# A change to a kernel

A Trainium2 kernel in Tile. Each change is traced through the code before it is run; then its result is given, and at the end why.

## The inputs

From the reference program:

~~~python
D_MODEL = 1024
BATCH = 1
SEQ = 256
DEPTH = 2
ATT_HEADS = 8
ATT_HEAD_DIM = 64
ATT_WIDTH = ATT_HEADS * ATT_HEAD_DIM
MOBA_BLOCK = 256
MOBA_TOPK = 3
MOBA_Q_CHUNK = 32
RET_HEADS = 4
RET_HEAD_DIM = 128
RET_WIDTH = RET_HEADS * RET_HEAD_DIM
RET_CHUNK = 128
ROPE_BASE = 10000.0
IN_PROJ_WIDTH = 3 * ATT_WIDTH + 4 * RET_WIDTH
D_FF = 2816
N_EXPERTS = 8
TOP_K = 2
EXPERT_D_FF = 2816
MOE_GROUP = 128
EPS = 1e-6
HEAD_DIM = 64
BLOCK_Q = 128
ROPE_THETA = 10000.0
GRID_W = 64
N_EVEN = (DEPTH + 1) // 2
N_ODD = DEPTH // 2
GMLP_GROUPS = 8
GMLP_GROUP_DIM = 64
GMLP_CHUNK = 128
GMLP_WIDTH = GMLP_GROUPS * GMLP_GROUP_DIM
DIFF_HEADS = 4
DIFF_D = 64
DIFF_V = 2 * DIFF_D
MLA_HEADS = 8
MLA_Q_RANK = 256
MLA_KV_RANK = 128
MLA_NOPE = 64
MLA_ROPE = 32
MLA_V = 64
GQA_Q_HEADS = 8
GQA_KV_HEADS = 2
GQA_GROUP = GQA_Q_HEADS // GQA_KV_HEADS
GQA_DIM = 64
EVEN_IN = 2 * GMLP_WIDTH + 2 * DIFF_HEADS * 2 * DIFF_D + DIFF_HEADS * DIFF_V
EVEN_OUT = GMLP_WIDTH + DIFF_HEADS * DIFF_V
def setup_inputs(seed=0):
    out = dict(first_inputs(seed))
    for name, value in second_inputs(seed + 1).items():
        if name != "x":
            out[name + "_2"] = value
    return out
def setup_inputs(seed=0):
    import zlib
    import numpy as np
    out = dict(_drawn_inputs(seed))
    spreads = {}
    factors = {'ret_out_g': 3.069,
     'ffn1_norm_2': 5.212,
     'ffn2_norm_2': 6.627,
     'ev_norm_2': 3.275,
     'ev_sgu_norm_2': 8.0,
     'ev_b_s_2': 7.55,
     'ev_q_norm_2': 8.0,
     'ev_k_norm_2': 8.0,
     'ev_lam_q1_2': 57.346,
     'ev_lam_k1_2': 56.753,
     'ev_lam_q2_2': 8.0,
     'ev_lam_k2_2': 5.119,
     'ev_sub_norm_2': 23.388,
     'od_norm_2': 8.0,
     'od_cq_norm_2': 8.0,
     'od_ckv_norm_2': 8.0,
     'od_mla_q_norm_2': 8.0,
     'od_mla_k_norm_2': 8.0,
     'od_gqa_q_norm_2': 8.0,
     'od_gqa_k_norm_2': 8.0}
    for name, (base, spread) in spreads.items():
        noise = np.random.default_rng([zlib.crc32(name.encode()), seed]).standard_normal(out[name].shape)
        drawn = base * np.exp(spread * noise) if base else spread * noise
        out[name] = __import__('jax').numpy.asarray(drawn.astype(out[name].dtype))
    for name, factor in factors.items():
        out[name] = (out[name] * factor).astype(out[name].dtype)
    return out
~~~

## The kernel

This version passes the check below. Parts that the changes do not touch are left out, as marked.

~~~python
import math
from contextlib import ExitStack
import numpy as np
import concourse.bass as bass
import concourse.tile as tile
from concourse import mybir
F32 = mybir.dt.float32
F32R = mybir.dt.float32r
I32 = mybir.dt.int32
U32 = mybir.dt.uint32
AF = mybir.ActivationFunctionType
ALU = mybir.AluOpType
AX = mybir.AxisListType
PSUM = bass.MemoryType.PSUM
P = 128
D = 1024
NKT = 8
DFF = 2816
NCH = DFF // 256
NFT = DFF // P
NE = 8
EPS = 1e-6
MAGIC = float(0x5F3759DF)
LAM_INIT = 0.8 - 0.6 * float(np.exp(-0.3 * 0))
class Block:
    def __init__(self, tc, a, es):
        self.tc, self.nc, self.a = tc, tc.nc, a
# ... lines 28 to 42 stand in the diff
        nc.scalar.activation(self.cs, craw, AF.Silu)
        self.ones = self.const("ones", [P, P])
        self.ident = self.const("ident", [P, P])
        self.x = [self.cp.tile([P, D], F32, name=f"x{t}") for t in range(2)]
    def const(self, name, shape, src=None, pool=None):
        t = (pool or self.cp).tile(shape, F32, name=f"c_{name}")
        self.nc.scalar.dma_start(t, self.a[name] if src is None else src)
        return t
    def bcast(self, name, src, n, pool):
# ... lines 52 to 65 stand in the diff
        self.nc.scalar.copy(h, src)
        self.nc.vector.tensor_sub(l, src, h.bitcast(F32))
    def mm3(self, out, lh, ll, rh, rl, start, stop):
        mm = self.nc.tensor.matmul
        mm(out, lh, rh, start=start, stop=False)
        mm(out, lh, rl, start=False, stop=False)
        mm(out, ll, rh, start=False, stop=stop)
    def rsqrt(self, ss, n, mean):
        nc = self.nc
        v, xh, y, d = (self.st.tile([P, n], F32, name=f"rs_{k}{n}", tag=f"rs_{k}{n}") for k in "vxyd")
        yi = self.st.tile([P, n], I32, name=f"rs_i{n}", tag=f"rs_i{n}")
        nc.vector.tensor_scalar(v, ss, 1.0 / mean, EPS, op0=ALU.mult, op1=ALU.add)
        nc.vector.tensor_scalar(yi, v.bitcast(I32), 1, None, op0=ALU.logical_shift_right)
        nc.vector.tensor_scalar(y.bitcast(I32), yi, -1.0, MAGIC, op0=ALU.mult, op1=ALU.add)
        nc.vector.tensor_scalar(xh, v, -0.5, None, op0=ALU.mult)
        for _ in range(3):
            if n == 1:
                nc.vector.scalar_tensor_tensor(d, y, xh, y, op0=ALU.mult, op1=ALU.mult)
            else:
                nc.vector.tensor_mul(d, y, y)
                nc.vector.tensor_mul(d, d, xh)
            nc.vector.scalar_tensor_tensor(y, d, 1.5, y, op0=ALU.add, op1=ALU.mult)
        return y
    def sumsq(self, src, n):
        s = self.st.tile([P, 1], F32, name="ss", tag="ss")
        junk = self.wk.tile([P, D], F32, name="junk", tag="junk", bufs=1)[:, :n]
        self.nc.scalar.activation(junk, src, AF.Square, accum_out=s)
        return s
    def group_rsqrt(self, src, groups, n):
        nc = self.nc
        sq = self.wk.tile([P, D], F32, name="junk", tag="junk", bufs=1)[:, :groups * n]
        nc.scalar.activation(sq.rearrange("p (g n) -> p g n", n=n), src, AF.Square)
        s = self.st.tile([P, groups], F32, name=f"gs{groups}", tag=f"gs{groups}")
        nc.vector.tensor_reduce(s, sq.rearrange("p (g n) -> p g n", n=n), AX.X, ALU.add)
        return self.rsqrt(s, groups, n)
    def transposed(self, src, n, out=None):
        p = self.pt.tile([P, 512], F32, name="pt", tag="pt")
        for j in range(n):
            self.nc.tensor.transpose(p[:, j * P:(j + 1) * P], src[:, j * P:(j + 1) * P], self.ident)
        return p[:, :n * P].rearrange("p (j n) -> p j n", n=P)
    def to_features(self, src, h, l, n, gain=None):
        nc = self.nc
        for g in range(0, n, 4):
            k = min(4, n - g)
            p = self.transposed(src[:, g * P:(g + k) * P], k)
            if gain is not None:
                t = self.wk.tile([P, 512], F32, name="tf", tag="tf")[:, :k * P].rearrange("p (j n) -> p j n", n=P)
                nc.vector.tensor_mul(t, p, gain[:, g:g + k].unsqueeze(2).to_broadcast([P, k, P]))
                p = t
            self.split(h[:, g:g + k], l[:, g:g + k], p)
    def features(self, t):
        return (self.hp.tile([P, NKT, P], F32R, name=f"hT{t}", tag=f"hT{t}"),
                self.hp.tile([P, NKT, P], F32R, name=f"lT{t}", tag=f"lT{t}"))
    def project(self, f, tiles, width=512, evac=None):
        for t in range(2):
            q = self.pa.tile([P, 512], F32, name="pa", tag="pa")[:, :width]
            per = NKT // len(tiles)
            for k in range(NKT):
                h, l = tiles[k // per]
                s = slice((k % per) * width, (k % per + 1) * width)
                self.mm3(q, f[t][0][:, k], f[t][1][:, k], h[:, s], l[:, s], k == 0, k == NKT - 1)
            evac(t, q)
    def out_product(self, f, src, nkt, evac, ts=(0, 1), hold=2):
        acc = {(t, c): self.pc.tile([P, 512], F32, name="acc", tag="pc") for t in ts for c in range(2)}
        n = nkt // 2
        held = []
        def part(i, t, w):
            for k in range(2):
                for c in range(2):
                    s = slice(k * D + c * 512, k * D + c * 512 + 512)
                    kt = 2 * i + k
                    self.mm3(acc[t, c], f[t][0][:, kt], f[t][1][:, kt], w[0][:, s], w[1][:, s], kt == 0, kt == nkt - 1)
        for i in range(n):
            w = self.weights(src[i])
            if i < n - hold:
                for t in ts:
                    part(i, t, w)
            else:
                held.append((i, w))
        for t in ts:
            for i, w in held:
# ... lines 147 to 159 stand in the diff
                g = self.wk.tile([P, 256], F32, name="g", tag="g")
                u = self.wk.tile([P, 256], F32, name="u", tag="u")
                if rstd is None:
                    nc.scalar.activation(g, q[:, :256], AF.Silu)
                    nc.vector.tensor_mul(u, g, q[:, 256:])
# ... lines 165 to 174 stand in the diff
    def softmax(self, s, n, kn, scale, pool, sums, mask=None):
        nc = self.nc
        e = pool.tile([P, 2, 256], F32, name="e", tag="e")[:, :n, :kn]
        m = self.st.tile([P, n], F32, name="mx", tag="mx")
        if mask is not None:
            nc.vector.scalar_tensor_tensor(e, s, scale, mask.unsqueeze(1).to_broadcast([P, n, kn]), op0=ALU.mult, op1=ALU.add)
            nc.vector.tensor_reduce(m, e, AX.X, ALU.max, negate=True)
            for j in range(n):
                nc.scalar.activation(e[:, j], e[:, j], AF.Exp, bias=m[:, j:j + 1], accum_out=sums[:, j:j + 1])
        else:
            nc.vector.tensor_reduce(m, s, AX.X, ALU.max, negate=True)
            nm = self.st.tile([P, n], F32, name="nm", tag="nm")
            nc.vector.tensor_scalar(nm, m, scale, None, op0=ALU.mult)
            for j in range(n):
                nc.scalar.activation(e[:, j], s[:, j], AF.Exp, bias=nm[:, j:j + 1], scale=scale, accum_out=sums[:, j:j + 1])
        return e
    def keys_first(self, e, n, kn, pool):
        nk = kn // P
        p = self.pt.tile([P, 512], F32, name="pt", tag="pt")
# ... lines 194 to 200 left out
    def rope(self, dst, src, tc_, ts_, heads, off, blocks, half, pool):
        nc = self.nc
        hd = off + blocks * 2 * half
        d3 = dst.rearrange("p (h d) -> p h d", h=heads)
        s3 = src.rearrange("p (h d) -> p h d", h=heads)
# ... lines 206 to 217 left out
    def gained_tables(self, cc, ss, gain, blocks, half, pool, name):
# ... lines 219 to 221 left out
        ts_ = pool.tile([P, 2, n], F32, name=f"ts_{name}")
        nc.vector.tensor_mul(tc_, cc, gain.unsqueeze(1).to_broadcast([P, 2, n]))
        for b in range(blocks):
            for i in range(2):
                a0, a1 = b * 2 * half + i * half, b * 2 * half + (1 - i) * half
# ... lines 227 to 260 stand in the diff
            self.credit -= 1
# ... lines 262 to 276 stand in the diff
            gm = gate()
            s = slice(c * 512, c * 512 + 512)
            m = self.wk.tile([P, 512], F32, name="tf", tag="tf")
            nc.vector.tensor_mul(m, p, gm[:, s])
            nc.vector.tensor_add(self.x[t][:, s], self.x[t][:, s], m)
        return evac
    def hybrid_mixer(self, l, f, gm, es):
        nc, tc, a = self.nc, self.tc, self.a
        mp = es.enter_context(tc.tile_pool(name=f"mix{l}", bufs=1))
        m2 = es.enter_context(tc.tile_pool(name=f"mixb{l}", bufs=2))
        rcc = self.const("ret_cc", [P, 2, P], pool=mp)
        rss = self.const("ret_ss", [P, 2, P], pool=mp)
        decay = self.const("decay", [P, 4, 384], pool=mp)
        mask = self.const("mask", [P, 256], pool=mp)
        gain = self.const("mix_g", [P, NKT], src=a["mix_g"][l], pool=mp)
        qT, kT, qrT, krT = (mp.tile([P, 4, 256], F32, name=f"{n}{l}") for n in ("qT", "kT", "qrT", "krT"))
        va, vr, gr = ([mp.tile([P, 512], F32, name=f"{n}{t}_{l}") for t in range(2)] for n in ("va", "vr", "gr"))
        om = [mp.tile([P, D], F32, name=f"om{t}_{l}") for t in range(2)]
        def to_T(dst):
            def evac(t, q):
                e = m2.tile([P, 512], F32, name="ev", tag="ev")
                nc.scalar.copy(e, q)
                nc.any.tensor_copy(dst[:, :, t * P:(t + 1) * P], self.transposed(e, 4))
            return evac
        def rotated(dst):
            def evac(t, q):
                e = m2.tile([P, 512], F32, name="ev", tag="ev")
                nc.scalar.copy(e, q)
                o = m2.tile([P, 512], F32, name="ro", tag="ro")
                self.rope(o, e, rcc[:, t], rss[:, t], 4, 0, 1, 64, m2)
                nc.any.tensor_copy(dst[:, :, t * P:(t + 1) * P], self.transposed(o, 4))
            return evac
        def keep(dst):
# ... lines 310 to 317 left out
        for t in range(2):
            kn = (t + 1) * P
            sums = self.st.tile([P, 8], F32, name="sums", tag="sums")
            o = self.pc.tile([P, 512], F32, name="acc", tag="pc")
            for g in range(2):
                s = [self.pc.tile([P, 512], F32, name="acc", tag="pc")[:, :2 * kn].rearrange("p (i k) -> p i k", i=2) for _ in range(2)]
# ... lines 324 to 340 left out
            nc.vector.tensor_scalar(oa, oa, r, None, op0=ALU.mult)
# ... lines 342 to 345 left out
        for h in range(4):
            p = self.pc.tile([P, 512], F32, name="acc", tag="pc")
            nc.tensor.matmul(p[:, :256], krT[:, h, :P], qrT[:, h, :], start=True, stop=True)
            nc.tensor.matmul(p[:, 256:384], krT[:, h, P:], qrT[:, h, P:], start=True, stop=True)
            s = m2.tile([P, 384], F32, name="sT", tag="sT", bufs=4)
            nc.vector.tensor_mul(s, p[:, :384], decay[:, h])
            sT.append(s)
        orr = []
        for t in range(2):
            o = self.pc.tile([P, 512], F32, name="acc", tag="pc")
            for h in range(4):
                c = slice(h * P, (h + 1) * P)
# ... lines 358 to 363 left out
            nc.scalar.copy(e, o)
# ... lines 365 to 367 left out
            orr.append(e)
        chunk(6, gate)
        mf = []
        for t in range(2):
            nc.vector.tensor_mul(om[t][:, 512:], orr[t], gr[t])
            mf.append(self.features(t))
# ... lines 374 to 415 stand in the diff
            iota = self.const("iota", [P, P], pool=mp)
            rw = self.const("router", [P, NKT, NE], pool=mp)
            hh = [mp.tile([P, D], F32R, name=f"hh{t}") for t in range(2)]
            hl = [mp.tile([P, D], F32R, name=f"hl{t}") for t in range(2)]
# ... lines 420 to 438 stand in the diff
                tile_ = lambda n, w, d=F32: mp.tile([P, w], d, name=f"{n}{t}")
                m8, i8, ix = tile_("m8", 8), tile_("i8", 8, U32), tile_("ix", 2)
                nc.vector.max(m8, lg[t])
                nc.vector.max_index(i8, m8, lg[t])
                nc.vector.tensor_copy(ix, i8[:, :2])
# ... lines 444 to 446 left out
                nc.vector.tensor_scalar(den, e2, 1.0, None, op0=ALU.add)
                nc.vector.reciprocal(den, den)
                nc.vector.tensor_mul(e2, e2, den)
                m1, m2, w = tile_("m1", 8), tile_("m2", 8), tile_("wt", 8)
                nc.vector.tensor_scalar(m1, iota[:, :NE], ix[:, 0:1], None, op0=ALU.is_equal)
                nc.vector.tensor_scalar(m2, iota[:, :NE], ix[:, 1:2], None, op0=ALU.is_equal)
                nc.vector.tensor_scalar(w, m1, den, None, op0=ALU.mult)
                nc.vector.scalar_tensor_tensor(w, m2, e2, w, op0=ALU.mult, op1=ALU.add)
                nc.vector.tensor_add(m1, m1, m2)
                mk.append(m1)
                wt.append(w)
            pos = []
            for t in range(2):
                q = self.pc.tile([P, 512], F32, name="acc", tag="pc")[:, :NE]
                if t == 1:
                    nc.tensor.matmul(q, self.ones, mk[0], start=True, stop=False)
                nc.tensor.matmul(q, tri, mk[t], start=t == 0, stop=True)
                o = mp.tile([P, NE], F32, name=f"off{t}")
                nc.vector.tensor_scalar(o, mk[t], -1000.0, 1000.0, op0=ALU.mult, op1=ALU.add)
                nc.vector.tensor_add(o, o, q)
                pos.append(o)
            q = self.pc.tile([P, 512], F32, name="acc", tag="pc")[:, :NE]
            for t in range(2):
                nc.tensor.matmul(q, self.ones, mk[t], start=t == 0, stop=t == 1)
            longest = mp.tile([P, 1], I32, name="longest")
            nc.vector.tensor_reduce(longest, q, AX.X, ALU.max)
            n_longest = nc.values_load(longest[0:1, 0:1], min_val=0, max_val=256,
                                       skip_runtime_bounds_check_because="an expert's list has no token twice, so its length is between 0 and 256")
            out = [mp.tile([P, D], F32, name=f"fo{t}") for t in range(2)]
            for t in range(2):
# ... lines 477 to 482 stand in the diff
                    o = m2.tile([P, P], F32R, name="oh", tag=f"oh{t}")
                    nc.vector.tensor_scalar(o, iota, at[t], None, op0=ALU.is_equal)
                    oh.append(o)
                p = self.pt.tile([P, 512], F32, name="pt", tag="pt")
                for t in range(2):
                    nc.tensor.transpose(p[:, t * P:(t + 1) * P], oh[t].bitcast(F32), self.ident)
# ... lines 489 to 502 stand in the diff
                yl = m2.tile([P, D], F32R, name="yl", tag="yl", bufs=1)
                def evac(t, c, p):
                    s = slice(c * 512, c * 512 + 512)
                    self.split(yh[:, s], yl[:, s], p)
                self.out_product({0: hid}, src, NFT, evac, ts=[0], hold=0)
                for t in range(2):
                    for c in range(2):
                        s = slice(c * 512, c * 512 + 512)
                        p = self.pc.tile([P, 512], F32, name="acc", tag="pc")
# ... lines 512 to 517 stand in the diff
                    for t in range(2):
                        at.append(m2.tile([P, 1], F32, name="at", tag=f"at{t}"))
                        nc.vector.tensor_scalar(at[t], pos[t][:, bass.ds(e, 1)], -float(P), None, op0=ALU.add)
                        w.append(m2.tile([P, 1], F32, name="wo", tag=f"wo{t}"))
                        nc.vector.tensor_copy(w[t], wt[t][:, bass.ds(e, 1)])
                    gu = a["moe_gu"][bass.ds(e, 1)].rearrange("a i p n -> (a i) p n")
# ... lines 524 to 539 stand in the diff
                    nc.vector.tensor_mul(out[t][:, s], out[t][:, s], self.mods[1, 5][:, s])
                    nc.vector.tensor_add(self.x[t][:, s], self.x[t][:, s], out[t][:, s])
    def final_norm(self):
        nc = self.nc
        with self.tc.tile_pool(name="fin", bufs=1) as pool:
            g = self.bcast("fin", self.a["final_norm_g"], D, pool)
            for t in range(2):
                r = self.rsqrt(self.sumsq(self.x[t], D), 1, D)
                for c in range(2):
                    s = slice(c * 512, c * 512 + 512)
                    nc.vector.scalar_tensor_tensor(self.x[t][:, s], self.x[t][:, s], r, g[:, s], op0=ALU.mult, op1=ALU.mult)
    def plain_norm(self, gain):
        f, r = [], []
        for t in range(2):
            f.append(self.features(t))
            self.to_features(self.x[t], *f[t], NKT, gain=gain)
            r.append(self.rsqrt(self.sumsq(self.x[t], D), 1, D))
        return f, r
    def gains(self, name, src, n=NKT):
        t = self.gp.tile([P, n], F32, name=f"g_{name}", tag=f"g{n}")
        self.nc.scalar.dma_start(t, src)
        return t
    def added(self, scale):
        def evac(t, c, p):
            s = slice(c * 512, c * 512 + 512)
            self.nc.vector.scalar_tensor_tensor(self.x[t][:, s], p, scale, self.x[t][:, s], op0=ALU.mult, op1=ALU.add)
        return evac
    def half_ffn(self, name, l):
# ... lines 568 to 574 stand in the diff
        r = self.group_rsqrt(src, groups, n)
        self.nc.vector.tensor_mul(d3, src.rearrange("p (g n) -> p g n", n=n), r.unsqueeze(2).to_broadcast([P, groups, n]))
    def even_mixer(self):
        nc, tc, a = self.nc, self.tc, self.a
        f, r = self.plain_norm(self.gains("ev", a["ev_norm"]))
        with ExitStack() as es:
            mp = es.enter_context(tc.tile_pool(name="ev", bufs=1))
            m2 = es.enter_context(tc.tile_pool(name="evb", bufs=2))
            gain = self.const("ev_out_g", [P, NKT], pool=mp)
            nc.vector.tensor_scalar(gain[:, 4:], gain[:, 4:], 1.0 - LAM_INIT, None, op0=ALU.mult)
            cc, ss = (self.const(f"dif_{n}", [P, 2, 64], pool=mp) for n in ("cc", "ss"))
            tabs = []
            for n in ("q", "k"):
                g = self.bcast(f"ev_{n}", a[f"ev_{n}_norm"], 64, mp)
                tabs.append(self.gained_tables(cc, ss, g, 1, 32, mp, f"ev_{n}"))
# ... lines 590 to 594 left out
            nc.vector.tensor_reduce(le, lp, AX.X, ALU.add)
# ... lines 596 to 598 left out
            nc.vector.tensor_scalar(nlam, nlam, -LAM_INIT, None, op0=ALU.add)
            sgu = self.bcast("sgu", a["ev_sgu_norm"], 512, mp)
            wsT = self.const("ev_wsT", [P, 8, P], pool=mp)
            bs = self.const("ev_bs", [P, 8], pool=mp)
            qT, kT = (mp.tile([P, 4, 256], F32, name=f"ev_{n}T") for n in "qk")
            v = [mp.tile([P, 512], F32, name=f"ev_v{t}") for t in range(2)]
            om = [mp.tile([P, D], F32, name=f"ev_om{t}") for t in range(2)]
# ... lines 606 to 620 left out
                o = self.pc.tile([P, 512], F32, name="acc", tag="pc")
                for g in range(2):
                    s = [self.pc.tile([P, 512], F32, name="acc", tag="pc").rearrange("p (i k) -> p i k", i=2) for _ in range(2)]
# ... lines 624 to 657 left out
                p = self.pc.tile([P, 512], F32, name="acc", tag="pc")
# ... lines 659 to 680 left out
    def odd_mixer(self):
        nc, tc, a = self.nc, self.tc, self.a
        f, r = self.plain_norm(self.gains("od", a["od_norm"]))
        with ExitStack() as es:
            mp = es.enter_context(tc.tile_pool(name="od", bufs=1))
            m2 = es.enter_context(tc.tile_pool(name="odb", bufs=2))
            cg = self.const("od_c_g", [P, 3], pool=mp)
            mcc, mss, acc, ass_ = (self.const(n, [P, 2, 32 if n[0] == "m" else 64], pool=mp) for n in ("mla_cc", "mla_ss", "ax_cc", "ax_ss"))
# ... lines 689 to 704 left out
            ch, cl = ([mp.tile([P, 3, P], F32R, name=f"od_c{n}{t}") for t in range(2)] for n in "hl")
            def first(t, q):
# ... lines 707 to 732 left out
                    p = self.pt.tile([P, 512], F32, name="pt", tag="pt")
# ... lines 734 to 750 left out
            for t in range(2):
                e = m2.tile([P, 768], F32, name="me", tag="me", bufs=1)
                e3 = e.rearrange("p (h d) -> p h d", d=96)
                for c in range(2):
                    q = self.pa.tile([P, 512], F32, name="pa", tag="pa")
                    s = slice(c * 512, c * 512 + 512)
                    self.mm3(q, ch[t][:, 2], cl[t][:, 2], ukv[0][:, s], ukv[1][:, s], True, True)
                    q3 = q.rearrange("p (h d) -> p h d", d=P)
                    nc.scalar.copy(e3[:, 4 * c:4 * c + 4, :64], q3[:, :, :64])
                    nc.scalar.copy(vc[t][:, c * 256:c * 256 + 256].rearrange("p (h d) -> p h d", d=64), q3[:, :, 64:])
                nc.vector.tensor_copy(e3[:, :, 64:], gv[t][:, P:].unsqueeze(1).to_broadcast([P, 8, 32]))
                heads96(e, mkT, mtab[1], t)
            self.project(f, [self.weights(a["od_w_in2"][j]) for j in range(2)], evac=second)
            for t in range(2):
                sums = self.st.tile([P, 8], F32, name="sums", tag="sums")
                o = self.pc.tile([P, 512], F32, name="acc", tag="pc")
                for g in range(4):
                    s = self.pc.tile([P, 512], F32, name="acc", tag="pc").rearrange("p (i k) -> p i k", i=2)
# ... lines 769 to 773 left out
            for t in range(2):
                sums = self.st.tile([P, 8], F32, name="sums", tag="sums")
                o = self.pc.tile([P, 512], F32, name="acc", tag="pc")
                for g in range(2):
                    s = [self.pc.tile([P, 512], F32, name="acc", tag="pc").rearrange("p (i k) -> p i k", i=2) for _ in range(2)]
                    for i in range(2):
                        for j in range(2):
                            b = slice(64 * j, 64 * j + 64)
                            nc.tensor.matmul(s[j][:, i], qT[b, 2 * g + i, t * P:(t + 1) * P], kT[b, 0, :], start=True, stop=True)
                    for j in range(2):
                        self.attend(t, s[j], 4 * j + 2 * g, 2, sums, 0.125, o, lambda h, k: gv[k][:, (h // 4) * 64:(h // 4) * 64 + 64], m2)
                self.normalized(om[t][:, 512:], o, sums)
            mf = []
            for t in range(2):
# ... lines 788 to 800 stand in the diff
        b = Block(tc, a, es)
        with ExitStack() as e1:
            b.modg = e1.enter_context(tc.tile_pool(name="modg", bufs=1))
# ... lines 804 to 809 stand in the diff
            for t in range(2):
                nc.sync.dma_start(b.x[t], a["x"][t])
            b.pump(99)
            b.first_mixer(0)
            if upto >= 1:
# ... lines 815 to 819 left out
            else:
                eab.close()
        b.gp = es.enter_context(tc.tile_pool(name="gains", bufs=2))
        steps = [b.final_norm, lambda: b.half_ffn("f1", 0), b.even_mixer, lambda: b.half_ffn("f2", 0),
                 lambda: b.half_ffn("f1", 1), b.odd_mixer, lambda: b.half_ffn("f2", 1)]
        for step in steps[:max(0, upto - 3)]:
            step()
        for t in range(2):
            nc.sync.dma_start(out[t], b.x[t])
def _rows(w, n=2):
    k, c = w.shape
    return np.ascontiguousarray(w.reshape(k // (n * P), n, P, c).transpose(0, 2, 1, 3).reshape(-1, P, n * c))
def _cols(w, width=512, per=4):
    k, c = w.shape
    w = w.reshape(k // (per * P), per, P, c // width, width)
    return np.ascontiguousarray(w.transpose(3, 0, 2, 1, 4).reshape(-1, P, per * width))
def _gate_up(g, u):
    k, f = g.shape
    return _cols(np.concatenate([g.reshape(k, f // 256, 256), u.reshape(k, f // 256, 256)], 2).reshape(k, 2 * f))
def _feat(v):
    return np.ascontiguousarray(v.reshape(-1, P).T)
def _constants():
    f = np.float32
    pos = np.arange(256, dtype=f)
# ... lines 844 to 848 left out
    def tok(v):
        return np.ascontiguousarray(v.reshape(2, P, -1).transpose(1, 0, 2).astype(f))
    c = {"ident": np.eye(P, dtype=f), "ones": np.ones((P, P), f)}
    c["tri"] = np.triu(np.ones((P, P), f), 1)
    c["iota"] = np.tile(np.arange(P, dtype=f), (P, 1))
    for name, (cc, ss) in {
        "ret": tables(pos, 64), "dif": tables(pos, 32), "mla": tables(pos, 16),
    }.items():
        c[f"{name}_cc"], c[f"{name}_ss"] = tok(cc), tok(ss)
    rc, rs = tables(pos // 64, 16)
    cc, cs = tables(pos % 64, 16)
    c["ax_cc"], c["ax_ss"] = tok(np.concatenate([rc, cc], 1)), tok(np.concatenate([rs, cs], 1))
# ... lines 861 to 867 left out
    c["decay"] = np.ascontiguousarray(dec.transpose(1, 0, 2).astype(f))
    return c
def _arrays(i):
    a = _constants()
    a["x"] = np.ascontiguousarray(i["x"].reshape(2, P, D))
# ... lines 873 to 880 stand in the diff
    a["w_in"] = np.stack([_cols(w[l]) for l in range(2)])
    a["w_out"] = np.stack([_rows(i["w_out"][l]) for l in range(2)])
    a["mix_g"] = np.stack([_feat(np.concatenate([i["att_out_g"][l], i["ret_out_g"][l]])) for l in range(2)])
    a["ffn_gu"] = _gate_up(i["ffn_w_gate"][0], i["ffn_w_up"][0])
    a["ffn_d"] = _rows(i["ffn_w_down"][0])
    a["router"] = np.ascontiguousarray(i["router_w"][0].reshape(NKT, P, NE).transpose(1, 0, 2))
    a["moe_gu"] = np.stack([_gate_up(i["moe_w_gate"][0, e], i["moe_w_up"][0, e]) for e in range(NE)])
    a["moe_d"] = np.stack([_rows(i["moe_w_down"][0, e]) for e in range(NE)])
    for n, m in (("f1", "ffn1"), ("f2", "ffn2")):
        gu, dn = i[f"{m}_w_gu_2"], i[f"{m}_w_down_2"]
        a[f"{n}_norm"] = np.stack([_feat(i[f"{m}_norm_2"][l]) for l in range(2)])
        a[f"{n}_gu"] = np.stack([_gate_up(gu[l][:, :DFF], gu[l][:, DFF:]) for l in range(2)])
        a[f"{n}_d"] = np.stack([_rows(dn[l]) for l in range(2)])
    a["ev_norm"] = _feat(i["ev_norm_2"][0])
    w = i["ev_w_in_2"][0].reshape(D, 5, 512)
    a["ev_w_in"] = _cols(w[:, [2, 3, 4, 1, 0]].reshape(D, 2560))
    a["ev_sgu_norm"] = i["ev_sgu_norm_2"].reshape(1, 512)
    a["ev_wsT"] = np.ascontiguousarray(i["ev_w_s_2"][0].transpose(2, 0, 1))
    a["ev_bs"] = np.ascontiguousarray(i["ev_b_s_2"][0].T)
    a["ev_q_norm"], a["ev_k_norm"] = i["ev_q_norm_2"], i["ev_k_norm_2"]
    a["ev_lam"] = np.concatenate([i[f"ev_lam_{n}_2"] for n in ("q1", "k1", "q2", "k2")], 1)
    a["ev_out_g"] = np.ascontiguousarray(np.concatenate([np.ones((P, 4), np.float32)] + [i["ev_sub_norm_2"].reshape(P, 1)] * 4, 1))
# ... lines 903 to 905 left out
    cq, ckv, kpe, gq, gk, gv = np.split(w, [256, 384, 416, 928, 1056], axis=1)
    a["od_w_in1"] = _cols(np.concatenate([cq, ckv, gk], 1))
    a["od_w_in2"] = _cols(gq.reshape(D, 8, 64)[:, [0, 4, 1, 5, 2, 6, 3, 7]].reshape(D, 512))
# ... lines 909 to 911 left out
    a["od_ukv"] = np.ascontiguousarray(i["od_w_ukv_2"][0])
# ... lines 913 to 932 left out
~~~

## The check

Each version is built for the chip and then run in the instruction-level simulator with its race detector on. The run must end, and the outputs must be finite and agree with the reference within bounds. A version can fail by a data race, a semaphore race, a deadlock, NaN or inf, wrong values, a read of memory that it has not written, or a refusal by the build. The simulator fills memory that was never written with NaN and refuses most reads of bytes that still belong to an earlier tile. Tile gives a tile its slot at its first write; tiles of one tag take their slots in the order in which the code first writes them, while other ready work may be reordered; a deadlock over slots is found when the kernel is built. The race detector takes semaphore waits and drains, with what follows from them, as order. Queue order serves between TensorE's matmuls and transposes, except in the row-tile case below; on another engine it does not order a compute instruction's write after an earlier compute instruction's read, whatever the distance. It also counts as data races, when nothing orders them, two engines on one PSUM bank and 32-partition quadrant, reads included; two matmuls from different row tiles of one tiling mode into one bank and quadrant; and two Pool instructions in which different Q7 cores both read or both write the same 16 partitions, the cores being counted from each operand's start partition. A wait on an engine's compute instruction covers its earlier compute instructions. Most reads of SBUF or PSUM bytes last written under another tensor's name are refused, padding included.

## Change 1, to the kernel above

~~~diff
--- before.py
+++ after.py
@@ -28,15 +28,14 @@
         nc = self.nc
         pool = lambda n, b, **k: es.enter_context(tc.tile_pool(name=n, bufs=b, **k))
         self.cp = pool("const", 1)
-        self.rawp = pool("raw", 3)
-        self.hip = pool("hi", 3)
-        self.lop = pool("lo", 3)
+        self.wp = (pool("raw", 3), pool("hi", 3), pool("lo", 3))
         self.hp = pool("ht", 1)
         self.wk = pool("wk", 2)
         self.st = pool("st", 4)
         self.pa = pool("pa", 2, space=PSUM)
         self.pt = pool("pt", 2, space=PSUM)
         self.pc = pool("pc", 4, space=PSUM)
+        self.rawx, self.n_raw = None, 0
         self.side, self.credit, self.rate = [], 0.0, 0.0
         craw = self.const("c", [P, NKT])
         self.cs = self.cp.tile([P, NKT], F32, name="cs")
@@ -52,14 +51,18 @@
         t = pool.tile([P, n], F32, name=f"b_{name}")
         self.nc.scalar.dma_start(t, src.partition_broadcast(P))
         return t
+    def raw(self):
+        self.n_raw += 1
+        pool = self.wp[0] if self.rawx is None or self.n_raw % 6 < 3 else self.rawx
+        return pool.tile([P, 2048], F32, name="raw", tag="raw")
     def weights(self, src, n=2048):
         nc = self.nc
         self.pump(self.rate)
-        r = self.rawp.tile([P, 2048], F32, name="raw", tag="raw")[:, :n]
+        r = self.raw()[:, :n]
         nc.sync.dma_start(r, src)
-        h = self.hip.tile([P, 2048], F32R, name="whi", tag="whi")[:, :n]
+        h = self.wp[1].tile([P, 2048], F32R, name="whi", tag="whi")[:, :n]
         nc.scalar.copy(h, r)
-        l = self.lop.tile([P, 2048], F32R, name="wlo", tag="wlo")[:, :n]
+        l = self.wp[2].tile([P, 2048], F32R, name="wlo", tag="wlo")[:, :n]
         nc.vector.tensor_sub(l, r, h.bitcast(F32))
         return h, l
     def split(self, h, l, src):
@@ -147,13 +150,21 @@
                 part(i, t, w)
             for c in range(2):
                 evac(t, c, acc[t, c])
-    def ffn_hidden(self, f, src, ts, hid, rstd=None, between=None):
-        nc = self.nc
+    def ffn_hidden(self, f, src, ts, hid, rstd=None, lazy=False, first=()):
+        nc = self.nc
+        late = []
+        def turn(m, t, u):
+            p = self.transposed(u, 2)
+            self.split(hid[t][0][:, 2 * m:2 * m + 2], hid[t][1][:, 2 * m:2 * m + 2], p)
         for m in range(NCH):
-            w = [self.weights(src[2 * m + i]) for i in range(2)]
+            w = list(first) if m == 0 else []
+            if not lazy:
+                w += [self.weights(src[2 * m + i]) for i in range(len(w), 2)]
             for t in ts:
                 q = self.pa.tile([P, 512], F32, name="pa", tag="pa")
                 for k in range(NKT):
+                    if len(w) <= k // 4:
+                        w.append(self.weights(src[2 * m + k // 4]))
                     h, l = w[k // 4]
                     s = slice((k % 4) * 512, (k % 4 + 1) * 512)
                     self.mm3(q, f[t][0][:, k], f[t][1][:, k], h[:, s], l[:, s], k == 0, k == NKT - 1)
@@ -165,10 +176,11 @@
                 else:
                     nc.scalar.activation(g, q[:, :256], AF.Silu, scale=rstd[t])
                     nc.vector.scalar_tensor_tensor(u, q[:, 256:], rstd[t], g, op0=ALU.mult, op1=ALU.mult)
-                p = self.transposed(u, 2)
-                self.split(hid[t][0][:, 2 * m:2 * m + 2], hid[t][1][:, 2 * m:2 * m + 2], p)
-            if between is not None:
-                between(m)
+                late.append((m, t, u))
+                if len(late) > 1:
+                    turn(*late.pop(0))
+        for x in late:
+            turn(*x)
     def hidden(self, pool, t):
         return (pool.tile([P, NFT, P], F32R, name=f"AH{t}", tag=f"AH{t}"),
                 pool.tile([P, NFT, P], F32R, name=f"AL{t}", tag=f"AL{t}"))
@@ -227,34 +239,43 @@
                 nc.vector.tensor_mul(ts_[:, :, a0:a0 + half], ss[:, :, a0:a0 + half],
                                      gain[:, a1:a1 + half].unsqueeze(1).to_broadcast([P, 2, half]))
         return tc_, ts_
-    def modulation(self, l, i, out, pool, scale_gain=None):
+    def mod(self, l, i):
         nc = self.nc
         state = {}
         def step(j):
             if j == 0:
-                state["acc"] = pool.tile([P, D], F32, name="ada", tag="ada", bufs=2)
-                nc.gpsimd.memset(state["acc"], 0.0)
-                nc.scalar.dma_start(state["acc"][0:1, :], self.a["ada_b"][l, i:i + 1, :])
+                state["acc"] = self.modp.tile([P, D], F32, name="ada", tag="ada", bufs=2)
+                if i in (2, 5):
+                    nc.gpsimd.memset(state["acc"], 0.0)
+                    nc.scalar.dma_start(state["acc"][0:1, :], self.a["ada_b"][l, i:i + 1, :])
             acc = state["acc"]
-            r = self.rawp.tile([P, 2048], F32, name="raw", tag="raw")
+            r = self.raw()
             nc.sync.dma_start(r, self.a["ada_w"][l, i, j])
             for k in range(2):
                 kt = 2 * j + k
+                if kt == 0 and i not in (2, 5):
+                    nc.vector.tensor_scalar(acc, r[:, :D], self.cs[:, :1], None, op0=ALU.mult)
+                    continue
                 nc.vector.scalar_tensor_tensor(acc, r[:, k * D:(k + 1) * D], self.cs[:, kt:kt + 1], acc, op0=ALU.mult, op1=ALU.add)
             if j < 3:
                 return
-            o = out()
-            if scale_gain is not None:
-                nc.scalar.dma_start(o, scale_gain.partition_broadcast(P))
-            for c in range(2):
-                s = slice(c * 512, c * 512 + 512)
-                p = self.pt.tile([P, 512], F32, name="pt", tag="pt")
-                nc.tensor.matmul(p, self.ones, acc[:, s], start=True, stop=True)
-                if scale_gain is not None:
-                    nc.vector.scalar_tensor_tensor(o[:, s], p, 1.0, o[:, s], op0=ALU.add, op1=ALU.mult)
-                else:
+            if i in (2, 5):
+                o = self.modg.tile([P, D], F32, name=f"mod{l}_{i}", tag="mg", bufs=2)
+                for c in range(2):
+                    s = slice(c * 512, c * 512 + 512)
+                    p = self.pt.tile([P, 512], F32, name="pt", tag="pt")
+                    nc.tensor.matmul(p, self.ones, acc[:, s], start=True, stop=True)
                     nc.scalar.copy(o[:, s], p)
-        return [lambda j=j: step(j) for j in range(4)]
+            else:
+                o = self.modg.tile([P, NKT], F32, name=f"mod{l}_{i}")
+                p = self.pt.tile([P, 512], F32, name="pt", tag="pt")[:, :NKT]
+                for k in range(NKT):
+                    nc.tensor.matmul(p[:, k:k + 1], acc[:, k * P:(k + 1) * P], self.ones[:, :1], start=True, stop=True)
+                nc.vector.tensor_add(o, p, self.ada_bf[:, l, i])
+                if i in (1, 4):
+                    nc.vector.scalar_tensor_tensor(o, o, 1.0, self.norm_gf[:, l, i // 4], op0=ALU.add, op1=ALU.mult)
+            self.mods[l, i] = o
+        self.side += [lambda j=j: step(j) for j in range(4)]
     def pump(self, n):
         self.credit += n
         while self.credit >= 1 and self.side:
@@ -262,15 +283,34 @@
             self.side.pop(0)()
         if not self.side:
             self.credit = 0.0
-    def modulated_norm(self, t, am, bm, pool):
-        nc = self.nc
-        r = self.rsqrt(self.sumsq(self.x[t], D), 1, D)
-        h = pool.tile([P, D], F32, name="h", tag="h", bufs=2)
+    def normed(self, t, pool):
+        nc = self.nc
+        s2 = self.st.tile([P, 2], F32, name="ss2", tag="ss2")
         for c in range(2):
-            s = slice(c * 512, c * 512 + 512)
-            nc.vector.scalar_tensor_tensor(h[:, s], self.x[t][:, s], r, am[:, s], op0=ALU.mult, op1=ALU.mult)
-            nc.vector.tensor_add(h[:, s], h[:, s], bm[:, s])
+            junk = self.wk.tile([P, 512], F32, name="junk", tag="junk", bufs=1)
+            nc.scalar.activation(junk, self.x[t][:, c * 512:c * 512 + 512], AF.Square, accum_out=s2[:, c:c + 1])
+        s = self.st.tile([P, 1], F32, name="ss", tag="ss")
+        nc.vector.tensor_add(s, s2[:, 0:1], s2[:, 1:2])
+        r = self.rsqrt(s, 1, D)
+        h = pool.tile([P, D], F32, name=f"h{t}", tag=f"h{t}")
+        for c in range(2):
+            nc.scalar.activation(h[:, c * 512:c * 512 + 512], self.x[t][:, c * 512:c * 512 + 512], AF.Copy, scale=r)
         return h
+    def affine(self, p, g, am, bm):
+        v = self.wk.tile([P, 512], F32, name="tf", tag="tf").rearrange("p (j n) -> p j n", n=P)
+        for j in range(4):
+            k = 4 * g + j
+            self.nc.scalar.activation(v[:, j], p[:, j], AF.Identity, bias=bm[:, k:k + 1], scale=am[:, k:k + 1])
+        return v
+    def modulated_features(self, t, am, bm, pool):
+        nc = self.nc
+        x = self.normed(t, pool)
+        h, l = self.features(t)
+        for g in range(2):
+            v = self.affine(self.transposed(x[:, g * 512:g * 512 + 512], 4), g, am, bm)
+            nc.vector.tensor_copy(h[:, 4 * g:4 * g + 4], v)
+            nc.vector.tensor_sub(l[:, 4 * g:4 * g + 4], v, h[:, 4 * g:4 * g + 4].bitcast(F32))
+        return h, l
     def gated_residual(self, gate):
         nc = self.nc
         def evac(t, c, p):
@@ -374,42 +414,29 @@
             self.to_features(om[t], *mf[t], NKT, gain=gain)
         self.out_product(mf, a["w_out"][l], NKT, self.gated_residual(gm))
     def first_mixer(self, l):
-        nc, tc, a = self.nc, self.tc, self.a
-        f = []
+        tc, mods = self.tc, self.mods
         with tc.tile_pool(name=f"mh{l}", bufs=1) as hp:
-            for t in range(2):
-                h = self.modulated_norm(t, self.mods[l, 1], self.mods[l, 0], hp)
-                f.append(self.features(t))
-                self.to_features(h, *f[t], NKT)
-        if l == 0:
-            for i in (2, 4, 3):
-                self.mod(0, i)
+            f = [self.modulated_features(t, mods[l, 1], mods[l, 0], hp) for t in range(2)]
+        for i in (2, 4, 3) if l == 0 else (4, 3, 5):
+            self.mod(l, i)
         self.rate = 0.75
         with ExitStack() as es:
-            self.hybrid_mixer(l, f, lambda: self.mods[l, 2], es)
+            self.hybrid_mixer(l, f, lambda: mods[l, 2], es)
+        self.pump(99)
     def modulated_ffn(self):
-        tc, a = self.tc, self.a
-        while (0, 3) not in self.mods:
-            self.pump(1)
-        f = []
+        tc, a, mods = self.tc, self.a, self.mods
         with tc.tile_pool(name="fh", bufs=1) as hp:
-            for t in range(2):
-                h = self.modulated_norm(t, self.mods[0, 4], self.mods[0, 3], hp)
-                f.append(self.features(t))
-                self.to_features(h, *f[t], NKT)
-        for i in (1, 0):
-            self.mod(1, i)
-        self.mod(0, 5)
-        for i in (2, 4, 3, 5):
-            self.mod(1, i)
-        self.rate = 0.75
+            f = [self.modulated_features(t, mods[0, 4], mods[0, 3], hp) for t in range(2)]
+        for l, i in ((0, 5), (1, 1), (1, 0), (1, 2)):
+            self.mod(l, i)
+        self.rate = 0.6
         with tc.tile_pool(name="fhid", bufs=1) as pool:
             hid = [self.hidden(pool, t) for t in range(2)]
             self.ffn_hidden(f, a["ffn_gu"], range(2), hid)
-            self.out_product(hid, a["ffn_d"], NFT, self.gated_residual(lambda: self.mods[0, 5]))
+            self.out_product(hid, a["ffn_d"], NFT, self.gated_residual(lambda: mods[0, 5]))
     def moe(self, eab):
         nc, tc, a = self.nc, self.tc, self.a
-        self.pump(99)
+        am, bm = self.mods[1, 4], self.mods[1, 3]
         with ExitStack() as es:
             mp = es.enter_context(tc.tile_pool(name="moe", bufs=1))
             tri = self.const("tri", [P, P], pool=mp)
@@ -420,19 +447,17 @@
             lg = []
             with tc.tile_pool(name="eh", bufs=1) as hp:
                 for t in range(2):
-                    h = self.modulated_norm(t, self.mods[1, 4], self.mods[1, 3], hp)
+                    h = self.normed(t, hp)
                     q = self.pc.tile([P, 512], F32, name="acc", tag="pc")[:, :NE]
                     for g in range(2):
                         s = slice(g * 512, g * 512 + 512)
-                        p = self.transposed(h[:, s], 4)
-                        hT = hp.tile([P, 4, P], F32, name="hTf", tag="hTf", bufs=2)
-                        nc.scalar.copy(hT, p)
+                        v = self.affine(self.transposed(h[:, s], 4), g, am, bm)
                         for k in range(4):
-                            nc.tensor.matmul(q, hT[:, k], rw[:, 4 * g + k], start=g + k == 0, stop=g + k == 4)
-                        self.split(hh[t][:, s], hl[t][:, s], h[:, s])
+                            nc.tensor.matmul(q, v[:, k], rw[:, 4 * g + k], start=g + k == 0, stop=g + k == 4)
                     v = mp.tile([P, NE], F32, name=f"lg{t}")
                     nc.vector.tensor_copy(v, q)
                     lg.append(v)
+                    self.split(hh[t], hl[t], h)
             eab.close()
             mk, wt = [], []
             for t in range(2):
@@ -477,6 +502,8 @@
                 nc.gpsimd.memset(out[t], 0.0)
             ap = es.enter_context(tc.tile_pool(name="moeh", bufs=1))
             m2 = es.enter_context(tc.tile_pool(name="moe2", bufs=2))
+            ex = ExitStack()
+            self.rawx = ex.enter_context(tc.tile_pool(name="rawx", bufs=3))
             def gather(at, par):
                 oh = []
                 for t in range(2):
@@ -489,14 +516,13 @@
                 ot = m2.tile([P, 256], F32R, name="ot", tag="ot")
                 nc.vector.tensor_copy(ot, p[:, :256])
                 f = self.features(par)
-                for part, dst, eng in ((hh, f[0], nc.scalar.copy), (hl, f[1], nc.vector.tensor_copy)):
-                    for g in range(2):
-                        p = self.pt.tile([P, 512], F32, name="pt", tag="pt")
-                        for k in range(4):
-                            s = slice((4 * g + k) * P, (4 * g + k + 1) * P)
-                            for t in range(2):
-                                nc.tensor.matmul(p[:, k * P:(k + 1) * P], part[t][:, s], oh[t], start=t == 0, stop=t == 1)
-                        eng(dst[:, 4 * g:4 * g + 4], p.rearrange("p (j n) -> p j n", n=P))
+                for g in range(2):
+                    p = self.pt.tile([P, 512], F32, name="pt", tag="pt").rearrange("p (j n) -> p j n", n=P)
+                    for k in range(4):
+                        s = slice((4 * g + k) * P, (4 * g + k + 1) * P)
+                        for i, (part, t) in enumerate(((hh, 0), (hh, 1), (hl, 0), (hl, 1))):
+                            nc.tensor.matmul(p[:, k], part[t][:, s], oh[t], start=i == 0, stop=i == 3)
+                    self.split(f[0][:, 4 * g:4 * g + 4], f[1][:, 4 * g:4 * g + 4], self.affine(p, g, am, bm))
                 return f, ot
             def down(src, hid, ot, w):
                 yh = m2.tile([P, D], F32R, name="yh", tag="yh", bufs=1)
@@ -512,6 +538,19 @@
                         nc.tensor.matmul(p, ot[:, t * P:(t + 1) * P], yh[:, s], start=True, stop=False)
                         nc.tensor.matmul(p, ot[:, t * P:(t + 1) * P], yl[:, s], start=False, stop=True)
                         nc.vector.scalar_tensor_tensor(out[t][:, s], p, w[t], out[t][:, s], op0=ALU.mult, op1=ALU.add)
+            nxt = gather([pos[t][:, 0:1] for t in range(2)], 0)
+            for e in range(NE):
+                f, ot = nxt
+                hid = self.hidden(ap, 0)
+                self.ffn_hidden([f], a["moe_gu"][e], [0], [hid])
+                if e + 1 < NE:
+                    nxt = gather([pos[t][:, e + 1:e + 2] for t in range(2)], (e + 1) % 2)
+                down(a["moe_d"][e], hid, ot, [wt[t][:, e:e + 1] for t in range(2)])
+            ex.close()
+            self.rawx = None
+            self.first = [self.weights(a["f1_gu"][0][i]) for i in range(2)]
+            wp = self.wp
+            self.wp = (es.enter_context(tc.tile_pool(name="ov", bufs=1)),) * 3
             with tc.If(n_longest > P):
                 with tc.For_i(0, NE, 1) as e:
                     at, w = [], []
@@ -524,16 +563,9 @@
                     dn = a["moe_d"][bass.ds(e, 1)].rearrange("a i p n -> (a i) p n")
                     f, ot = gather(at, 0)
                     hid = self.hidden(ap, 0)
-                    self.ffn_hidden([f], gu, [0], [hid])
+                    self.ffn_hidden([f], gu, [0], [hid], lazy=True)
                     down(dn, hid, ot, w)
-            nxt = gather([pos[t][:, 0:1] for t in range(2)], 0)
-            for e in range(NE):
-                f, ot = nxt
-                hid = self.hidden(ap, e % 2)
-                self.ffn_hidden([f], a["moe_gu"][e], [0], [hid])
-                if e + 1 < NE:
-                    nxt = gather([pos[t][:, e + 1:e + 2] for t in range(2)], (e + 1) % 2)
-                down(a["moe_d"][e], hid, ot, [wt[t][:, e:e + 1] for t in range(2)])
+            self.wp = wp
             for t in range(2):
                 for c in range(2):
                     s = slice(c * 512, c * 512 + 512)
@@ -568,7 +600,8 @@
         f, r = self.plain_norm(self.gains(name, self.a[f"{name}_norm"][l]))
         with self.tc.tile_pool(name=f"hid_{name}{l}", bufs=1) as pool:
             hid = [self.hidden(pool, t) for t in range(2)]
-            self.ffn_hidden(f, self.a[f"{name}_gu"][l], range(2), hid, rstd=r)
+            self.ffn_hidden(f, self.a[f"{name}_gu"][l], range(2), hid, rstd=r, first=self.first)
+            self.first = ()
             self.out_product(hid, self.a[f"{name}_d"][l], NFT, self.added(0.5))
     def grouped_rms(self, dst, src, groups, n):
         d3 = dst.rearrange("p (g n) -> p g n", n=n)
@@ -788,13 +821,6 @@
                 mf.append(self.features(t))
                 self.to_features(om[t], *mf[t], NKT)
             self.out_product(mf, a["od_w_out"], NKT, self.added(1.0))
-    def mod(self, l, i):
-        g = {1: self.a["norm_mix_g"][l:l + 1, :], 4: self.a["norm_ffn_g"][l:l + 1, :]}.get(i)
-        def out():
-            tag = {0: "mB", 1: "mA", 2: "mg", 3: "mB", 4: "mA", 5: "mg"}[i]
-            self.mods[l, i] = (self.modg if tag == "mg" else self.modp).tile([P, D], F32, name=f"mod{l}_{i}", tag=tag, bufs=2 if tag == "mg" else 1)
-            return self.mods[l, i]
-        self.side += self.modulation(l, i, out, self.modp, g)
 def program(tc, a, out, upto=99):
     nc = tc.nc
     with ExitStack() as es:
@@ -804,6 +830,8 @@
             eab = ExitStack()
             b.modp = eab.enter_context(tc.tile_pool(name="modp", bufs=1, side="right"))
             b.mods = {}
+            b.ada_bf = b.const("ada_bf", [P, 2, 6, NKT], pool=b.modg)
+            b.norm_gf = b.const("norm_gf", [P, 2, 2, NKT], pool=b.modg)
             b.mod(0, 1)
             b.mod(0, 0)
             b.pump(5)
@@ -873,8 +901,8 @@
     a["c"] = _feat(i["c"][0])
     a["ada_w"] = np.ascontiguousarray(i["ada_w"].reshape(2, 4, 2, P, 6, D).transpose(0, 4, 1, 3, 2, 5).reshape(2, 6, 4, P, 2 * D))
     a["ada_b"] = np.ascontiguousarray(i["ada_b"].reshape(2, 6, D))
-    a["norm_mix_g"] = np.ascontiguousarray(i["norm_mix_g"])
-    a["norm_ffn_g"] = np.ascontiguousarray(i["norm_ffn_g"])
+    a["ada_bf"] = np.ascontiguousarray(i["ada_b"].reshape(2, 6, NKT, P).transpose(3, 0, 1, 2))
+    a["norm_gf"] = np.ascontiguousarray(np.stack([i["norm_mix_g"], i["norm_ffn_g"]], 1).reshape(2, 2, NKT, P).transpose(3, 0, 1, 2))
     pair = [0, 2, 1, 3, 4, 6, 5, 7]
     w = i["w_in"].reshape(2, D, 56, 64)
     w = w[:, :, pair + [8 + h for h in pair] + list(range(16, 56))].reshape(2, D, 3584)
~~~

### Trace

1. Hunks in order.
- Pools: `self.wp` holds raw, hi and lo (3 buffers each); `rawx` and `n_raw` are new.
- `raw()` alternates between two raw pools.
- `ffn_hidden`: `late`, `lazy` and `first` replace `between`.
- `mod`: i in (2, 5) stays a [P, D] row broadcast; the others become [P, 8] feature columns in `modg`.
- `normed`, `affine`, `modulated_features`: the affine moves behind the transpose.
- `first_mixer`, `modulated_ffn`: queue order, and `pump(99)` at the end of the mixer.
- `moe`: router through `affine`; `hh`/`hl` hold the unmodulated h; pools `rawx`, then `ov`; the overflow `If` comes after the main loop; `hidden(ap, 0)`.
- `half_ffn` passes `self.first`. Host arrays `ada_bf` and `norm_gf` are new.

2. `raw()`: with `rawx` None it always takes `self.wp[0]`. With `rawx` set, n_raw mod 6 of 0, 1, 2 takes raw and 3, 4, 5 takes rawx, three slots each. Each raw tile is read by `nc.scalar.copy(h, r)` and `tensor_sub(l, r, ...)` of the same call, so no tile is held across a later `raw()`. No slot cycle.

3. `late`: tag u has 2 buffers. Trip 1 writes u0. Trip 2 writes u1, then `turn` transposes u0. Trip 3 writes into u0's slot, whose only readers precede it in code order. The last tile is flushed by `for x in late`. For m=10 it writes hid columns 20 and 21; NFT is 22. Every hid column is written before `out_product`.

4. `first`: for m == 0, `w = list(first)` has length 2, so `range(2, 2)` loads nothing. Who sets `self.first` before `half_ffn`? `__init__` does not, but `moe` assigns it, and the steps after `moe` are the only printed callers. The data is `a["f1_gu"][0][i]`, i = 0, 1, and the first such step is `half_ffn("f1", 0)`, whose src[0] and src[1] are those same slabs. Two of three hi/lo slots stay held across the `If` and `final_norm`. Do the overflow weights need them? No: `self.wp` is by then the `ov` pool three times, and raw, whi and wlo are separate tags in it. At m=1 of f1 the third slot is free, and the fourth tile waits on first[0], whose matmuls come earlier. Clear.

5. `lazy` with one slot per tag: k=0 loads w[0], k=0..3 use it, k=4 executes `w.append(self.weights(src[2 * m + 1]))` and writes the same slot. w[0] has no reader after k=3 because `ts` is [0]. `out_product` runs with hold=0, so each slab is used at once. An eager load would have been a cycle here; this one is not.

6. `mod` for columns. kt=0 is written by `tensor_scalar(acc, r[:, :D], self.cs[:, :1], None, op0=ALU.mult)`, which covers all D before any accumulation, so no memset is missing. `matmul(p[:, k:k + 1], acc[:, k * P:...], self.ones[:, :1], start=True, stop=True)` gives [128 features, 1], the sum over partitions. Eight groups share a bank. Each `start` clears bits, not data, as the Trainium skill's PSUM page says, and each group closes in one matmul, so earlier columns keep their values. The bias `ada_bf` is reshaped (2,6,8,128) and transposed (3,0,1,2), so `[:, l, i]` is [P, 8] with feature k*128+p. `norm_gf[:, l, i // 4]` picks mix for i=1 and ffn for i=4. Both tables are loaded before the first `b.mod`.

7. Do the column tiles share a slot? `mod{l}_{i}` has no tag in a bufs=1 pool. Existing tiles such as `name=f"off{t}"`, assigned to `o`, are both live, so the name separates them. The eight names differ. Tag mg (2 buffers) is written in the order (0,2), (0,5), (1,2), (1,5). (1,2) takes (0,2)'s slot after mixer 0; (1,5) takes (0,5)'s after `modulated_ffn`'s evacuations.

8. Are the entries ready? In `modulated_ffn`, 16 steps are queued and there are 22+11 `weights` calls at 0.6, giving 19.8 credits; all 16 steps run, with (0,5) complete within the first seven calls, before the down product. `first_mixer` ends in `pump(99)`, so (0,4), (0,3), (1,4), (1,3) and (1,5) exist before use, and `modp` is idle before `eab.close()`. (0,2) takes four steps, and w_in has 14 slabs at 0.75. Lines 815-819 are left out; the printed credits suffice without them.

9. `normed`: the two accumulations fill columns 0 and 1 of `s2`, and `tensor_add` joins them. junk keeps one tag at the larger [P, D]. `AF.Copy` with `scale=r`, a [P, 1] fp32 SBUF operand, fits the Trainium skill's ScalarE form with a per-partition pointer scale. `affine` reads PSUM on ScalarE and writes all four 128-column parts of tf before its readers.

10. Router: `start=g + k == 0`, and stop only at g=1, k=3. q lies in a pc bank while the transposes use pt, so their clearing does not reach q. `hh` + `hl` now carry x*r.

11. Gather: four matmuls per k, start at (hh,0), stop at (hl,1), one open group in the bank. Does an empty slot poison results? It holds 0*am+bm = bm, finite, and its column of `oh` is zero, so its row of `ot` is zero in `down`. It contributes zero. `split` then gives the hi and lo features.

12. `hidden(ap, 0)` every expert: hid(e+1) is first written after `down(e)` in code, so its slot is waited for, not lost. Features alternate parity; gather(e+1) writes the other pair.

13. Space in `moe`, bytes per partition:
- const 9280; raw, hi, lo 73728; ht 16384; wk 12288.
- st about 3840 (some tags unseen).
- modg 8192+384+128+256 = 8960.
- moe 512+512+256+16384+8192+about 800 = 26656.
- moeh 22528; moe2 2048+2048+8192+256 = 12544.
- rawx 24576.

The sum is 210784 against about 208 KiB (224 KiB less the 16 KiB carveout), leaving about 2 KB. The unseen st tags would need seventeen or so more 128-byte entries to exceed it. `ov` is 24576 and opens after `ex.close()`, so the peak does not rise. Small risk remains.

14. Moving the `If`: `out` is accumulated by both parts, so the order only changes rounding. `pos - 128` selects the overflow tokens as before. `ov` may lie over `rawx` bytes; its raw, whi and wlo are each written before being read, and Tile orders the reuse after the rawx readers.

15. Weighing: no ordering, value or slot fault is found. The riskiest new access is the one-slot weight load in the dynamic loop beside the held `self.first`, closed by `self.wp = (es.enter_context(...),) * 3` together with `if len(w) <= k // 4`. What doubt is left sits in the tight SBUF total and in the builder's acceptance of Copy with a pointer scale. The expectation is a pass.

Verdict before the run: it passes the check (chance of passing: 84 in 100).

### Result

The version passed the check.

## Why change 1 passed

A near version deadlocked:

~~~text
DeadlockException: Deadlock detected!
Tile whi_10638 (needed by I-10553, BassTileConditionalBlock from kernel.py::552) is waiting for a slot of tag 'whi' (without tag= or offset=, a tile's tag is its name) of pool 'hi' (bufs=3); only 2 of that tag's slots are held (by whi_10543, whi_10549), but this control-flow block can't start until as many are free as its body uses.
If the tiles on a line above must be live at the same time, raise bufs= for their tag or give some of them another tag.
  line 954, in kernel: with tile.TileContext(nc) as tc:
~~~

From that version to this one:

~~~diff
--- before.py
+++ after.py
@@ -29,7 +29,5 @@
         pool = lambda n, b, **k: es.enter_context(tc.tile_pool(name=n, bufs=b, **k))
         self.cp = pool("const", 1)
-        self.rawp = pool("raw", 3)
-        self.hip = pool("hi", 3)
-        self.lop = pool("lo", 3)
+        self.wp = (pool("raw", 3), pool("hi", 3), pool("lo", 3))
         self.hp = pool("ht", 1)
         self.wk = pool("wk", 2)
@@ -56,5 +54,5 @@
     def raw(self):
         self.n_raw += 1
-        pool = self.rawp if self.rawx is None or self.n_raw % 6 < 3 else self.rawx
+        pool = self.wp[0] if self.rawx is None or self.n_raw % 6 < 3 else self.rawx
         return pool.tile([P, 2048], F32, name="raw", tag="raw")
     def weights(self, src, n=2048):
@@ -63,7 +61,7 @@
         r = self.raw()[:, :n]
         nc.sync.dma_start(r, src)
-        h = self.hip.tile([P, 2048], F32R, name="whi", tag="whi")[:, :n]
+        h = self.wp[1].tile([P, 2048], F32R, name="whi", tag="whi")[:, :n]
         nc.scalar.copy(h, r)
-        l = self.lop.tile([P, 2048], F32R, name="wlo", tag="wlo")[:, :n]
+        l = self.wp[2].tile([P, 2048], F32R, name="wlo", tag="wlo")[:, :n]
         nc.vector.tensor_sub(l, r, h.bitcast(F32))
         return h, l
@@ -505,5 +503,6 @@
             ap = es.enter_context(tc.tile_pool(name="moeh", bufs=1))
             m2 = es.enter_context(tc.tile_pool(name="moe2", bufs=2))
-            self.rawx = es.enter_context(tc.tile_pool(name="rawx", bufs=3))
+            ex = ExitStack()
+            self.rawx = ex.enter_context(tc.tile_pool(name="rawx", bufs=3))
             def gather(at, par):
                 oh = []
@@ -548,6 +547,9 @@
                     nxt = gather([pos[t][:, e + 1:e + 2] for t in range(2)], (e + 1) % 2)
                 down(a["moe_d"][e], hid, ot, [wt[t][:, e:e + 1] for t in range(2)])
+            ex.close()
             self.rawx = None
             self.first = [self.weights(a["f1_gu"][0][i]) for i in range(2)]
+            wp = self.wp
+            self.wp = (es.enter_context(tc.tile_pool(name="ov", bufs=1)),) * 3
             with tc.If(n_longest > P):
                 with tc.For_i(0, NE, 1) as e:
@@ -564,4 +566,5 @@
                     self.ffn_hidden([f], gu, [0], [hid], lazy=True)
                     down(dn, hid, ot, w)
+            self.wp = wp
             for t in range(2):
                 for c in range(2):
~~~

The easiest place to break is the overflow block. It is traced while `self.first = [self.weights(a["f1_gu"][0][i]) for i in range(2)]` holds two of the three `whi` slots of pool `hi`. Those tiles are last read in `half_ffn("f1", 0)`, after the `If`.

In the near version the block's weights came from that same pool. Its message names the rule: a control-flow block "can't start until as many are free as its body uses". Two slots were held by `whi_10543` and `whi_10549`, so one was free; the body needed more. The slots could come free only after the block, hence the cycle. The rule is the message's; the exact count that the body reserves is not printed.

Here `self.wp = (es.enter_context(tc.tile_pool(name="ov", bufs=1)),) * 3` gives the block its own `raw`, `whi` and `wlo` slots, and `self.wp = wp` puts the old pools back before `half_ffn`. One slot per tag is enough because `lazy=True` loads the second slab only at k = 4, after the last reader of the first, and `hold=0` uses each down slab at once. `ex.close()` frees three 8192-byte `rawx` slots, exactly what `ov` takes, so the SBUF peak does not rise.

On a chip. No chip run of this version is shown, and a pass in the simulator leaves that open.

The trace in hindsight. The forecast was right. Steps 4, 5 and 15 decided it: they find the two held slots, the separate `ov` pool and the one-slot lazy load. They do not state the block-entry rule that the near message gives.

Step 2 is false in part: "Each raw tile is read by `nc.scalar.copy(h, r)`". The raw tile in `mod` is read by `tensor_scalar` or `scalar_tensor_tensor`. Its conclusion stands, as those reads are also in the same step.

Step 5's remark "An eager load would have been a cycle here" is not shown. The first slab's matmuls do not need the second slab, and no run with an eager load in `ov` is printed. The verdict does not rest on it.

Step 13 recounts to 210784 bytes of about 208 KiB, about 2 KB left, but its 3840 for `st` is an estimate over unseen tags. Step 8 leans on left-out lines for the mixer's slab calls and the second mixer. The pass settles both step 15 doubts for the build and simulator: the space fits, and Copy with a pointer scale is accepted.

To carry over. When weights are prefetched before a Tile conditional block and read only after it, check that each tag that they share with the weights of the block's body still has, as the message puts it, as many free slots as the body uses, or that the body's weights come from a separate pool; fitting the straight-line order is not enough.
